# A change to a kernel

A Trainium2 kernel in raw Bass. Each change is traced through the code before it is run; then its result is given, and at the end why.

## The inputs

From the reference program:

~~~python
D_MODEL = 1024
BATCH = 1
SEQ = 256
DEPTH = 2
N_A_LAYERS = DEPTH // 2
N_B_LAYERS = DEPTH - N_A_LAYERS
MLSTM_HEADS = 4
MLSTM_INNER = 2 * D_MODEL
MLSTM_HEAD_DIM = MLSTM_INNER // MLSTM_HEADS
CONV_WIDTH = 4
MLSTM_CHUNK = 128
ATTN_HEADS = 16
ATTN_HEAD_DIM = D_MODEL // ATTN_HEADS
MOBA_BLOCK = 256
MOBA_TOPK = 3
MOBA_QCHUNK = 32
N_EXPERTS = 16
N_GROUPS = 4
EXPERTS_PER_GROUP = N_EXPERTS // N_GROUPS
MOE_TOPK = 2
D_FF_EXPERT = 512
MOE_ROW_BLOCK = 256
DEEPNORM_ALPHA = (2.0 * DEPTH) ** 0.25
DEEPNORM_BETA = (8.0 * DEPTH) ** -0.25
LN_EPS = 1e-5
N_MOD_PER_LAYER = 6
D_FF = 2816
FFN_RESID = 0.5
EPS = 1e-6
GM_WIDTH = 512
GM_GROUPS = 4
GM_GROUP_DIM = GM_WIDTH // GM_GROUPS
GM_CHUNK = 128
MLA_HEADS = 8
MLA_Q_RANK = 384
MLA_KV_RANK = 256
MLA_NOPE = 64
MLA_ROPE = 32
MLA_QK_DIM = MLA_NOPE + MLA_ROPE
MLA_V = 64
MLA_WIDTH = MLA_HEADS * MLA_V
ROPE_THETA = 10000.0
Q_BLOCK = 128
SSD_HEADS = 8
SSD_HEAD_DIM = 64
SSD_INNER = SSD_HEADS * SSD_HEAD_DIM
SSD_GROUPS = 2
def setup_inputs(seed=0):
    out = dict(first_inputs(seed))
    for name, value in second_inputs(seed + 1).items():
        if name != "x":
            out[name + "_2"] = value
    return out
def setup_inputs(seed=0):
    import zlib
    import numpy as np
    out = dict(_drawn_inputs(seed))
    spreads = {}
    factors = {'a_gn_g': 8.0,
     'a_skip': 8.0,
     'gm_v_norm_2': 7.39,
     'mla_q_norm_2': 8.0,
     'mla_kv_norm_2': 5.56,
     'mla_q_gain_2': 8.0,
     'mla_k_gain_2': 8.0,
     'ssd_conv_b_2': 3.019}
    for name, (base, spread) in spreads.items():
        noise = np.random.default_rng([zlib.crc32(name.encode()), seed]).standard_normal(out[name].shape)
        drawn = base * np.exp(spread * noise) if base else spread * noise
        out[name] = __import__('jax').numpy.asarray(drawn.astype(out[name].dtype))
    for name, factor in factors.items():
        out[name] = (out[name] * factor).astype(out[name].dtype)
    return out
~~~

## The kernel

This version passes the check below. Parts that the changes do not touch are left out, as marked.

~~~python
from contextlib import ExitStack
import numpy as np
import concourse.bass as bass
from concourse import mybir
F32 = mybir.dt.float32
F32R = mybir.dt.float32r
I32 = mybir.dt.int32
ALU = mybir.AluOpType
ACT = mybir.ActivationFunctionType
AX = mybir.AxisListType
P = 128
T = 256
TT = T // P
D = 1024
DC = D // P
DEPTH = 2
# ... lines 17 to 29 left out
NE = 16
# ... lines 31 to 66 left out
PAIRS = NE // 2
# ... lines 68 to 86 left out
        self.sem, self.seen = sem, {}
    def upto(self, who, n=1):
        self.seen[who] = self.seen.get(who, 0) + n
        return self.seen[who]
def build(nc, A, out):
    ctx = ExitStack()
    with ctx:
        def sb(name, shape, dt=F32):
            return ctx.enter_context(nc.sbuf_tensor(name, shape, dt))
        def sem(name):
            return ctx.enter_context(nc.semaphore(name))
        wring = sb("wring", [P, WSLOTS, WCOLS])
        with nc.sbuf_tensor("Xt", [P, TT, D], F32) as Xt:
            pass
        X = sb("X", [P, DC, T])
        H = sb("H", [P, DC, T])
        with nc.sbuf_tensor("H2", [P, DC, T], F32) as H2:
            pass
        x_hi = sb("x_hi", [P, DC, T])
        with nc.sbuf_tensor("ada_parts", [P, DC * T], F32) as ada_parts:
            pass
        x_lo = sb("x_lo", [P, DC, T])
        with nc.sbuf_tensor("SQ", [P, DC, T], F32) as SQ:
            pass
        sq_lo = sb("sq_lo", [P, DC, T])
        pcol = sb("pcol", [P, 4, P])
        ident = sb("ident", [P, P])
# ... lines 114 to 119 left out
        over_flag = sb("over_flag", [1, DEPTH], I32)
        mods = sb("mods", [P, 112])
        lnv = sb("lnv", [P, 6, DC])
# ... lines 123 to 125 left out
        wr = sb("wr", [P, DC, NE])
# ... lines 127 to 141 left out
        nrm = sb("nrm", [P, 2, T])
        sm = sb("sm", [P, 540])
        with nc.sbuf_tensor("arena", [P, 18904], F32) as arena:
            pass
        with ExitStack() as overlay:
            def part(name, shape):
                return overlay.enter_context(nc.sbuf_tensor(name, shape, F32))
# ... lines 149 to 165 left out
        yacc = [ctx.enter_context(nc.psum_tensor(f"yacc{i}", [P, 512], F32)) for i in range(4)]
        def ysum(m):
            return yacc[m // 2][:, (m % 2) * T:(m % 2 + 1) * T]
        def view(off, *shape, parts=P):
            n = int(np.prod(shape))
            v = arena[0:parts, off:off + n]
            if len(shape) == 2:
                return v.rearrange("p (a b) -> p a b", a=shape[0])
            if len(shape) == 3:
                return v.rearrange("p (a b c) -> p a b c", a=shape[0], b=shape[1])
            return v
# ... lines 177 to 205 left out
        h_ready = Signal(sem("h_ready"))
        h2_ready = Signal(sem("h2_ready"))
# ... lines 208 to 240 left out
        w_hi_ready, w_lo_ready = ([sem(f"{name}_{part}_ready") for name in ("gate", "up", "down")]
# ... lines 242 to 248 left out
        wt_hi_ready, wt_lo_ready = sem("wt_hi_ready"), sem("wt_lo_ready")
        x_hi_ready, x_lo_ready = Signal(sem("x_hi_ready")), Signal(sem("x_lo_ready"))
# ... lines 251 to 257 stand in the diff
        scattered = sem("scattered")
        over_landed, over_filled, over_moved, over_up, over_silu, over_scaled, over_hid, over_down = (
            [sem(f"over_{what}{l}") for l in range(DEPTH)]
            for what in ("landed", "filled", "moved", "up", "silu", "scaled", "hid", "down"))
# ... lines 262 to 289 left out
        def bank_of(name):
            return bank[uses[name] % 4]
        def full(name):
            k = uses[name]
            return bank_full[k % 4], k // 4 + 1
        def drained(name):
            k = uses[name]
            return bank_drained[k % 4], k // 4 + 1
# ... lines 298 to 359 left out
        adar = [ada_parts[:, 512 * (i + 1):512 * (i + 2)] for i in range(2)]
# ... lines 361 to 367 stand in the diff
        hidT = view(3328, FE // P, P)
        tok_hi, tok_lo = (t[:, :, :].rearrange("p k t -> p (k t)").rearrange("p (i k c) -> p i k c", i=TT, k=DC)
# ... lines 370 to 372 left out
        slots4 = w_hi[:, 1, 2, 2 * T:4 * T].rearrange("p (i e s) -> p i e s", i=TT, e=4)
# ... lines 374 to 422 left out
        def _(pe):
            mm = nc.tensor.matmul
            def fill(name):
                k = len(uses)
                uses[name] = k
                if k >= 4:
                    pe.wait_ge(bank_drained[k % 4], k // 4)
                return bank[k % 4]
            def filled(name, ins):
                ins.then_inc(bank_full[uses[name] % 4], 1)
# ... lines 433 to 464 left out
            def out_product(l, q, hf, m):
# ... lines 466 to 469 left out
                for a in range(2):
# ... lines 471 to 474 left out
                    for i in range(TT):
                        for n, (x, w) in enumerate(((x_hi, w_hi), (x_hi, w_lo), (x_lo, w_hi))):
                            last = mm(yacc[2 * hf + i][:, :], x[:, k, i * P:(i + 1) * P].bitcast(F32R),
                                      w[:, a, :].bitcast(F32R), start=(k == n == 0), stop=(k == DC - 1 and n == 2),
                                      skip_group_check=True)
# ... lines 480 to 482 left out
            def column_sums(name, src, n, fresh=None, moved=None):
                b = fill(name)
                for k in range(n):
                    if fresh is not None:
                        pe.wait_ge(fresh.sem, fresh.upto("pe"))
                    if moved is not None:
                        pe.wait_ge(*drained(f"{moved}{k}"))
# ... lines 490 to 506 left out
            def ada_unit(n):
                w = weights(f"ada{n}")[:, 0:DC * 512].rearrange("p (k n) -> p k n", k=DC)
                b = fill(f"ada{n}")
                for k in range(DC):
                    g = 32 * (k % 4)
                    last = mm(b[g:g + 32, :], cT[:, k, :], w[:, k, :], start=(k < 4), stop=(k >= DC - 4),
                              skip_group_check=True)
# ... lines 514 to 640 left out
            def layer_norm(tag):
                column_sums(f"{tag}.mean", X, DC, sum_ready)
                column_sums(f"{tag}.var", SQ, DC, squared)
            def turn_tokens():
                pe.wait_ge(x_ready.sem, x_ready.upto("pe", DC))
                for n in range(4):
                    hf, i = divmod(n, 2)
                    b = fill(f"xt{n}")
                    for m in range(4):
                        last = nc.tensor.transpose(b[:, m * P:(m + 1) * P], X[:, 4 * hf + m, i * P:(i + 1) * P], ident[:, :])
                    filled(f"xt{n}", last)
                    full_drained[f"xt{n}"] = drained(f"xt{n}")
# ... lines 653 to 670 left out
            def swiglu(tag):
# ... lines 672 to 674 left out
                def up(i, j, fresh=False):
                    for g in range(2):
# ... lines 677 to 681 left out
                        def whole(c, start, stop):
                            return mm(b[:, :], r(w_hi[:, j % 2, g, c * HB:(c + 1) * HB]),
                                      r(h_split[:, c, :, :].rearrange("p a t -> p (a t)")), start=start, stop=stop,
                                      skip_group_check=True)
# ... lines 686 to 732 left out
                for s in range(STEPS):
                    tags.append(f"{tag}.{s}")
# ... lines 735 to 755 stand in the diff
                    for j in range(i + 1):
                        last = mm(b[:, i * NE:(i + 1) * NE], upper[:, j, i * P:(i + 1) * P], mask_t[:, j, :],
                                  start=(j == 0), stop=(j == i))
# ... lines 759 to 772 stand in the diff
                    pe.wait_ge(gated_ready, PAIRS * l + p + 1)
                    b = fill(f"moe{l}.S{p}")
                    for j in range(TT):
                        nc.tensor.transpose(b[:, j * P:(j + 1) * P],
                                            slots4[:, j, 2 * (p % 2):2 * (p % 2) + 2, :].rearrange("p e s -> p (e s)"), ident[:, :])
                    for j in range(TT):
# ... lines 779 to 786 stand in the diff
                turn_slots(0)
                pe.wait_ge(over_summed, l + 1)
                b = fill(f"over{l}")
                filled(f"over{l}", mm(b[0:1, 0:1], sm[:, 264:265], ones[:, 0:1], start=True, stop=True))
# ... lines 791 to 802 left out
                def scatter(p):
                    for step in ("S", "d0", "d1"):
                        pe.wait_ge(*drained(f"moe{l}.{step}{p}"))
                    for m in range(DC):
                        if p == PAIRS - 1 and m and m % 2 == 0:
                            last.then_inc(part_scattered, 1)
                        for n, part in enumerate((ye_hi, ye_lo)):
                            last = mm(ysum(m), part[:, m * P:(m + 1) * P].bitcast(F32R), S_e[p % 2].bitcast(F32R),
                                      start=(p == n == 0 and m % 2 == 0), stop=(p == PAIRS - 1 and n == 1 and m % 2 == 1),
                                      skip_group_check=True)
                    last.then_inc(scattered, 1)
                for p in range(PAIRS):
                    if p % 2 == 0:
                        for n in range(4):
                            pe.wait_ge(*drained(f"moe{l}.xg{p // 2}.{n}"))
                    x = XG[:, :, (p % 2) * P:(p % 2 + 1) * P]
# ... lines 819 to 824 stand in the diff
                        pe.wait_ge(slots_ready, PAIRS // 2 * l + (p + 1) // 2 + 1)
                        gather((p + 1) // 2)
                    pe.wait_ge(*drained(f"moe{l}.u{p}"))
                    b = fill(f"moe{l}.hT{p}")
                    for c in range(FE // P):
                        last = nc.tensor.transpose(b[:, c * P:(c + 1) * P], hide[:, c * P:(c + 1) * P], ident[:, :])
# ... lines 831 to 834 left out
                    pe.wait_ge(*drained(f"moe{l}.hT{p}"))
                    for n in range(2):
                        halves(f"moe{l}.d{n}{p}", hidT, FE // P, w, slice(n * 512, (n + 1) * 512))
                scatter(PAIRS - 1)
# ... lines 839 to 846 stand in the diff
                for k in last_uses:
                    pe.wait_ge(bank_drained[k % 4], k // 4 + 1)
                for i in range(TT):
                    last = nc.tensor.transpose(bank[0][0:NE, i * P:(i + 1) * P],
                                               gate_o[:, i, :], ident[:, :])
# ... lines 852 to 861 left out
                with pe.Fori(0, NE) as e:
                    pe.wait_ge(over_landed[l], e * 48 + 48)
                    for n in range(blocks):
# ... lines 865 to 870 left out
                        for m in range(DC):
                            last = mm(ysum(m), wd[:, n, m * P:(m + 1) * P], hid_o, start=False, stop=False,
                                      skip_group_check=True)
# ... lines 874 to 905 left out
            def moba():
                for n in range(2):
                    w = weights(f"bv{n}")[:, 0:DC * 512].rearrange("p (k n) -> p k n", k=DC)
                    for i in range(TT):
                        b = fill(f"bv{n}.{i}")
                        for k in range(DC):
                            if n == i == 0:
                                pe.wait_ge(h2_ready.sem, h2_ready.upto("pe"))
# ... lines 914 to 1125 left out
        def _(act):
            f = nc.scalar.activation
            def evac(name, dst, src=None, func=ACT.Copy, last=True, **kw):
                act.wait_ge(*full(name))
                ins = f(dst, bank_of(name)[0:dst.shape[0], 0:T] if src is None else src, func, **kw)
                if last:
                    ins.then_inc(drain_sem(name), 1)
# ... lines 1133 to 1151 left out
            def high(phase, q):
# ... lines 1153 to 1160 left out
                f(part_tile(0, phase, q).bitcast(F32R), raw_tile(phase, q), ACT.Copy).then_inc(wt_hi_ready, 1)
            for k in range(DC):
                act.wait_ge(h_ready.sem, h_ready.upto("act"))
                f(x_hi[:, k, :].bitcast(F32R), H[:, k, :], ACT.Copy).then_inc(x_hi_ready.sem, 1)
# ... lines 1165 to 1215 left out
            def squares(fresh, moved=None):
                for k in range(DC):
                    if moved is None:
                        act.wait_ge(fresh.sem, fresh.upto("act"))
                    else:
                        act.wait_ge(*drained(f"{moved}{k}"))
                    f(SQ[:, k, :], X[:, k, :], ACT.Square).then_inc(squared.sem, 1)
            def layer_norm(tag, outs):
                squares(centered)
                evac(f"{tag}.var", nrm[:, 0, :], func=ACT.Sqrt, scale=1.0 / D, bias=eps_ln[:, :])
                for n, (dst, ready) in enumerate(outs):
                    for k in range(DC):
                        act.wait_ge(normed.sem, normed.upto("act"))
                        offset = lnv[:, 2 * n + 1, k:k + 1] if dst is not X else vec("ln_b", (2 * DEPTH - 1) * DC + k)
                        f(dst[:, k, :], dst[:, k, :], ACT.Identity, bias=offset).then_inc(ready.sem, 1)
# ... lines 1231 to 1237 left out
                f(x_std, x_ss, ACT.Sqrt, scale=1.0 / D, bias=eps_rms[:, :]).then_inc(std_ready.sem, 1)
            def scale_rows():
# ... lines 1240 to 1253 stand in the diff
                        name = f"moe{l}.xg{q}.{n}"
                        evac(name, XG[:, 2 * n:2 * n + 2, :].rearrange("p k s -> p (k s)"), bank_of(name)[:, :])
# ... lines 1256 to 1261 stand in the diff
                    for n in range(2):
# ... lines 1263 to 1270 stand in the diff
                    for e in range(0, NE, 2):
                        act.wait_ge(over_filled[l], e // 2 + 2)
                        f(gbc[:, e:e + 2, :].rearrange("p a t -> p (a t)"), bank[0][:, :], ACT.Copy) \
                            .then_inc(over_moved[l], 1)
                    with act.Fori(0, NE) as e:
                        for n in range(FE // HB):
                            act.wait_ge(over_up[l], e * (FE // HB) + n + 1)
                            f(sg_o, bank[1][:, 0:T], ACT.Silu).then_inc(over_silu[l], 1)
            def swiglu(tag, n, gain, l, phase):
                k0, d0, u0 = uses[f"{tag}.0"], n * STEPS, tags.index(f"{tag}.0")
                def high(i, j, part):
                    u = u0 + j
                    act.wait_ge(w_landed[u % WSLOTS], i * 48 + 48 * (u // WSLOTS + 1))
                    f(w_hi[:, j % 2, part, :].bitcast(F32R), wring[:, u % WSLOTS, part * DC * HB:(part + 1) * DC * HB],
                      ACT.Copy).then_inc(w_hi_ready[part], 1)
                def step(i, j, ahead=2):
                    first = isinstance(i, int) and i == j == 0
                    for g in range(2):
# ... lines 1289 to 1292 left out
                        f(right[:, g, :], bank[k % 4][:, T:2 * T], ACT.Copy).then_inc(right_ready, 1)
# ... lines 1294 to 1306 left out
                for kk in range(DC // 2):
                    act.wait_ge(*full(f"{tag}.x{kk}"))
# ... lines 1309 to 1364 left out
            act.wait_ge(*full("xt3"))
# ... lines 1366 to 1368 left out
            for l in range(DEPTH):
# ... lines 1370 to 1374 left out
                for k in range(DC):
# ... lines 1376 to 1379 left out
                    f(x_hi[:, k, :].bitcast(F32R), H[:, k, :], ACT.Copy).then_inc(x_hi_ready.sem, 1)
# ... lines 1381 to 1491 left out
        def _(dve):
            v = nc.vector
            tt, ts, stt = v.tensor_tensor, v.tensor_scalar, v.scalar_tensor_tensor
            steps = [0]
            def link(ins):
                ins.then_inc(dve_steps, 1)
                steps[0] += 1
                dve.wait_ge(dve_steps, steps[0])
            def moved(name, ins):
                ins.then_inc(drain_sem(name), 1)
            def rows(ap, n):
                return ap.unsqueeze(1).broadcast_to([ap.shape[0], n, ap.shape[1]])
            def each(ap, n):
                return ap.unsqueeze(2).broadcast_to([ap.shape[0], ap.shape[1], n])
# ... lines 1506 to 1582 left out
            def log1p_exp(e, u, d, z):
# ... lines 1584 to 1586 left out
                ts(z, d, 0.0, None, ALU.is_equal).then_inc(plus_one.sem, 1)
# ... lines 1588 to 1597 left out
            stt(lrow[7], lrow[1], -1.0, lrow[1], ALU.mult, ALU.max).then_inc(abs_ready.sem, 1)
# ... lines 1599 to 1602 left out
            tt(lrow[3], lrow[0], lrow[4], ALU.subtract).then_inc(stab_ready.sem, 1)
# ... lines 1604 to 1607 left out
            def mlstm_num(h):
                dve.wait_ge(*full(f"den{h}"))
# ... lines 1610 to 1615 left out
                for a in range(2):
                    name = f"num{h}.{a}"
                    dve.wait_ge(*full(name))
                    moved(name, tt(hm[:, 2 * a:2 * a + 2, :], bank_of(name)[:, :].rearrange("p (a t) -> p a t", a=2),
                                   rows(den_s, 2), ALU.mult))
                dve.wait_ge(*full(f"gmean{h}"))
                moved(f"gmean{h}", ts(nrm[:, 1, :], bank_of(f"gmean{h}")[:, 0:T], -1.0 / DH, None, ALU.mult))
                dve.wait_ge(*drained(f"gmean{h}"))
                tt(hm, hm, rows(nrm[:, 1, :], DHC), ALU.add).then_inc(hc_ready.sem, 1)
# ... lines 1625 to 1636 left out
            for h in range(NH):
# ... lines 1638 to 1643 left out
                for i in range(TT):
                    dve.wait_ge(*full(f"v{h}.{i}"))
# ... lines 1646 to 1648 left out
                dve.wait_ge(*full(f"mbc{h}"))
# ... lines 1650 to 1653 left out
                dve.wait_ge(*full(f"mS{h}"))
# ... lines 1655 to 1660 left out
            def layer_norm(tag, layer, s, outs=()):
# ... lines 1662 to 1672 left out
                for m in range(DC):
# ... lines 1674 to 1679 left out
                    else:
                        dve.wait_ge(scattered, PAIRS * (layer + 1))
                    stt(X[:, m, :], ysum(m), mod(layer, s, 2, m), X[:, m, :], ALU.mult, ALU.add) \
                        .then_inc(sum_ready.sem, 1)
                dve.wait_ge(*full(f"{tag}.mean"))
                moved(f"{tag}.mean", ts(nrm[:, 1, :], bank_of(f"{tag}.mean")[:, 0:T], -1.0 / D, None, ALU.mult))
                dve.wait_ge(*drained(f"{tag}.mean"))
                for m in range(DC):
                    tt(X[:, m, :], X[:, m, :], nrm[:, 1, :], ALU.add).then_inc(centered.sem, 1)
                dve.wait_ge(*drained(f"{tag}.var"))
                link(v.reciprocal(nrm[:, 0, :], nrm[:, 0, :]))
                if not outs:
                    for m in range(DC):
                        stt(X[:, m, :], X[:, m, :], g[:, m:m + 1], nrm[:, 0, :], ALU.mult, ALU.mult).then_inc(normed.sem, 1)
                    normed.upto("dve", DC)
                    return
                for n, (dst, _, _, ready) in enumerate(outs):
                    for m in range(DC):
                        stt(dst[:, m, :], X[:, m, :], lnv[:, 2 * n, m:m + 1], nrm[:, 0, :], ALU.mult, ALU.mult) \
# ... lines 1699 to 1724 stand in the diff
                link(tt(e, e, each(tot, NE), ALU.mult))
                link(tt(selp, e, rows(brb[:, :], TT), ALU.add))
                s4 = s3(200, TT * NGRP, EPG)
                pairs = s3(232, 6, TT * NGRP)
                for n, (i, j) in enumerate([(i, j) for i in range(EPG) for j in range(i + 1, EPG)]):
# ... lines 1730 to 1743 left out
                first_best(selp, top, o1, rank16[:, :], NE)
                link(stt(sm[:, 200:232], sm[:, 304:336], 2 * NEG, sm[:, 200:232], ALU.mult, ALU.add))
                first_best(selp, top, o2, rank16[:, :], NE)
                tt(sm[:, 304:336], sm[:, 304:336], sm[:, 336:368], ALU.add).then_inc(route_ready.sem, 1)
                dve.wait_ge(route_ready.sem, route_ready.upto("dve"))
                link(tt(gate, e, o1, ALU.mult))
# ... lines 1750 to 1755 stand in the diff
                dve.wait_ge(*drained(f"rank{l}"))
            def by_slots(table, e, n):
                return table[:, :, e:e + n].unsqueeze(3).broadcast_to([P, TT, n, SLOTS])
            def fill_slots(l, q):
                numbers = slot_no[:, :].unsqueeze(1).unsqueeze(1).broadcast_to([P, TT, 4, SLOTS])
                tt(slots4.bitcast(F32R), numbers, by_slots(number_t, 4 * q, 4), ALU.is_equal).then_inc(slots_ready, 1)
            def weigh_slots(l, p):
# ... lines 1763 to 1770 stand in the diff
                tt(gate_o, gate_t, over, ALU.mult)
                v.tensor_reduce(sm[:, 264:265], sm[:, 232:264], AX.X, ALU.add).then_inc(over_summed, 1)
                dve.wait_ge(*full(f"over{l}"))
                moved(f"over{l}", v.tensor_copy(sm[0:1, 265:266], bank_of(f"over{l}")[0:1, 0:1]))
                dve.wait_ge(*drained(f"over{l}"))
                ts(over_flag[0:1, l:l + 1], sm[0:1, 265:266], 0.5, None, ALU.is_gt).then_inc(flagged, 1)
                def turned(p):
                    name = f"moe{l}.S{p}"
                    dve.wait_ge(*full(name))
                    v.tensor_copy(S_e[p % 2].bitcast(F32R), bank_of(name)[:, 0:T])
# ... lines 1781 to 1791 stand in the diff
                    moved(f"moe{l}.u{p}",
                          stt(hide.rearrange("p (k c) -> p c k", k=FE // P),
                              bank_of(f"moe{l}.u{p}")[:, :].rearrange("p (c k) -> p c k", k=FE // P), slot_gate[p % 2],
                              sge.rearrange("p (c k) -> p c k", k=FE // P), ALU.mult, ALU.mult))
                    if p < PAIRS - 1:
                        turned(p + 1)
                    for n in range(2):
                        name = f"moe{l}.d{n}{p}"
# ... lines 1800 to 1807 stand in the diff
                    with dve.Fori(0, NE) as e:
# ... lines 1809 to 1814 left out
                    dve.wait_ge(over_down[l], NE * blocks)
            def swiglu(tag, n, gain, l, ahead):
                k0, d0, u0 = uses[f"{tag}.0"], n * STEPS, tags.index(f"{tag}.0")
                def low(i, j, part):
                    dve.wait_ge(w_hi_ready[part], i * BODY + (d0 + j + 1))
                    tt(w_lo[:, j % 2, part, :].bitcast(F32R),
                       wring[:, (u0 + j) % WSLOTS, part * DC * HB:(part + 1) * DC * HB], w_hi[:, j % 2, part, :],
                       ALU.subtract).then_inc(w_lo_ready[part], 1)
# ... lines 1823 to 1874 left out
            def attention(tag, heads, score):
# ... lines 1876 to 1878 left out
                def scores(h):
                    name, c, S = f"{tag}.s{h}", 64 + 8 * (h % 2), Ss[h % 2]
                    dve.wait_ge(*full(name))
# ... lines 1882 to 1886 left out
                    ts(sm[:, c:c + 2], sm[:, c + 4:c + 6], -1.0, None, ALU.mult).then_inc(score_ready.sem, 1)
                def normed(h):
# ... lines 1889 to 1892 left out
                    ts(E[:, 1, :], E[:, 1, :], sm[:, c + 7:c + 8], None, ALU.mult).then_inc(prob_ready.sem, 1)
# ... lines 1894 to 1898 left out
            def rotary_angles():
                two_pi = 2 * np.pi
                c1 = 6.28125
                c2 = float(np.float32(np.round((two_pi - c1) * 2.0 ** 22) / 2.0 ** 22))
                c3 = float(np.float32(two_pi - c1 - c2))
                magic = 1.5 * 2.0 ** 23
                dve.wait_ge(small_landed, 16 * N_SMALL)
                link(v.tensor_copy(posf[:, :], posi[:, :]))
                ang, sn, cs = sm[:, 500:532], trig[:, 1, :, :].rearrange("p i d -> p (i d)"), trig[:, 0, :, :].rearrange("p i d -> p (i d)")
                for i in range(TT):
                    last = ts(ang[:, i * HR:(i + 1) * HR], invf[:, :], posf[:, i:i + 1], None, ALU.mult)
                link(last)
                link(ts(cs, ang, 1.0 / two_pi, magic, ALU.mult, ALU.add))
                link(ts(cs, cs, magic, None, ALU.subtract))
                for c in (c1, c2, c3):
                    link(stt(ang, cs, -c, ang, ALU.mult, ALU.add))
                lim = 3.1415925
                link(ts(sn, ang, lim, -lim, ALU.min, ALU.max))
                link(ts(cs, ang, np.pi / 2, None, ALU.add))
# ... lines 1918 to 1934 stand in the diff
                swiglu(*halves[n], True)
            def half_step(n):
# ... lines 1937 to 1939 left out
                for y in range(4):
# ... lines 1941 to 1946 left out
                    stt(x, yacc[y][:, :], 0.5, x, ALU.mult, ALU.add).then_inc(xt_ready, 1)
            ffn_weights(0)
            for l in range(DEPTH):
# ... lines 1950 to 1952 left out
                for k in range(DC):
                    kk, a = divmod(k, 2)
                    name = f"mx{l}.x{kk}"
                    dve.wait_ge(*full(name))
# ... lines 1957 to 1983 left out
                dve.wait_ge(*full(f"{t}dt"))
# ... lines 1985 to 1988 left out
                stt(a8, x8, -1.0, x8, ALU.mult, ALU.max).then_inc(abs_ready.sem, 1)
# ... lines 1990 to 1994 left out
                for n, src in enumerate((Qt, Kt)):
                    ss = sm[:, 96 + 16 * n:112 + 16 * n]
                    if n:
                        dve.wait_ge(*full(f"{t}wT"))
# ... lines 1999 to 2001 left out
                    v.tensor_reduce(ss, qksq.rearrange("p (h d) -> p h d", d=QK), AX.X, ALU.add).then_inc(qkstd_ready.sem, 1)
# ... lines 2003 to 2027 left out
                for g in range(GMG):
                    dve.wait_ge(*full(f"{t}sp{g}"))
# ... lines 2030 to 2036 left out
                for i in range(TT):
                    dve.wait_ge(*full(f"{t}xs{i}"))
# ... lines 2039 to 2041 left out
                for g in range(SG):
                    dve.wait_ge(*full(f"{t}cb{g}"))
# ... lines 2044 to 2052 left out
                def output(c):
                    name = f"{t}y{2 * c}"
                    dve.wait_ge(*full(name))
# ... lines 2056 to 2079 left out
                for n in range(NB):
# ... lines 2081 to 2087 left out
                    for m in range(DC):
                        name, gate = f"{t}br{n}.{m}", sig[n % 2][:, m, :]
                        dve.wait_ge(*full(name))
# ... lines 2091 to 2104 left out
                def add_out(hf):
                    for i in range(TT):
                        dve.wait_ge(o_summed, DC * l + 4 * (hf + 1))
                        x = Xt[:, i, hf * 512:(hf + 1) * 512]
                        tt(x, yacc[2 * hf + i][:, :], x, ALU.add).then_inc(xt_ready, 1)
# ... lines 2110 to 2117 left out
        def _(sp):
# ... lines 2119 to 2161 left out
            def moe(l):
                assert nxt[0] == moe_first[l][0]
# ... lines 2164 to 2169 stand in the diff
                            sp.wait_ge(*moe_first[l][1][n])
                        elif n < MOE_SLOTS:
                            sp.wait_ge(*arena_left[l][n - WSLOTS])
                        else:
                            sp.wait_ge(*moe_unit_used(l, n - MOE_SLOTS))
                        src, e = mats[m // 2], 2 * p + m % 2
# ... lines 2176 to 2183 stand in the diff
                        for n, src in enumerate(mats_over):
                            sp.dma_start(wring[:, n, 0:D * FE // P].rearrange("p (k n) -> p k n", k=src.shape[2]),
                                         src[:, one, :, :].rearrange("p e k n -> p (e k) n")) \
                                .then_inc(over_landed[l], 16)
                    expert(slice(0, 1))
                    with sp.Fori(1, NE) as e:
                        sp.wait_ge(over_down[l], e * (FE // HB))
                        expert(bass.ds(e, 1))
                    sp.wait_ge(over_down[l], NE * (FE // HB))
# ... lines 2193 to 2202 left out
            for n in range(2 * DI // 512):
                load(f"a_w_in{n}", (A["a_w_in"][0][:, n * 512:(n + 1) * 512], DC))
                if n == 2:
                    with nc.allow_non_contiguous_dma(reason="small tables"):
                        sp.dma_start(wif[:, :, :], A["a_w_if"][0].rearrange("(k p) n -> p k n", p=P)).then_inc(small_landed, 16)
                        sp.dma_start(bif[:, :], A["a_b_if"].rearrange("o (g h) -> h (o g)", h=NH)).then_inc(small_landed, 16)
                        sp.dma_start(wr[:, :, :], A["moe_w_router"].rearrange("(k p) n -> p k n", p=P)).then_inc(small_landed, 16)
# ... lines 2210 to 2259 left out
            for n in range(4):
                hf, i = divmod(n, 2)
                sp.wait_ge(*x_piece(3 * DEPTH, n))
# ... lines 2263 to 2266 left out
        def _(pool):
            g = nc.gpsimd
            n_steps = [0]
            def link(ins):
                ins.then_inc(pool_steps, 1)
                n_steps[0] += 1
                pool.wait_ge(pool_steps, n_steps[0])
# ... lines 2274 to 2291 left out
            g.affine_select(out=ident[:, :], in_=ident[:, :], compare_op=ALU.not_equal, fill=1.0, base=0,
# ... lines 2293 to 2296 left out
            g.affine_select(out=alibi[:, :, :], in_=alibi[:, :, :], compare_op=ALU.is_ge, fill=NEG, **r_less_c)
# ... lines 2298 to 2310 stand in the diff
                    pool.wait_ge(wt_hi_ready, first + q + 1)
                    g.tensor_tensor(part_tile(1, f"mix{l}", q).bitcast(F32R), raw_tile(f"mix{l}", q),
                                    part_tile(0, f"mix{l}", q), ALU.subtract).then_inc(wt_lo_ready, 1)
# ... lines 2314 to 2334 left out
~~~

## The check

Each version is built for the chip and then run in the instruction-level simulator with its race detector on. The run must end, and the outputs must be finite and agree with the reference within bounds. A version can fail by a data race, a semaphore race, a deadlock, NaN or inf, wrong values, a read of memory that it has not written, or a refusal by the build. The simulator fills memory that was never written with NaN and refuses most reads of bytes that still belong to an earlier tile.

## Change 1, to the kernel above

~~~diff
--- before.py
+++ after.py
@@ -251,7 +251,9 @@
         y_hi_ready, y_lo_ready = Signal(sem("y_hi_ready")), Signal(sem("y_lo_ready"))
         slots_ready = sem("slots_ready")
         gated_ready = sem("gated_ready")
+        tok_turned = sem("tok_turned")
         tok_split = sem("tok_split")
+        tok_lowered = sem("tok_lowered")
         ye_ready = sem("ye_ready")
         over_summed = sem("over_summed")
         flagged = sem("flagged")
@@ -361,7 +363,6 @@
         hm = H2[:, 0:DHC, :]
         hsq = H2[:, DHC:2 * DHC, :]
         XG = view(0, DC, 2 * P)
-        Htok = view(0, TT, DC, P)
         slot_g = view(2048, TT, 2, SLOTS)
         sge = view(2304, FE)
         hide = view(2816, FE)
@@ -735,21 +736,26 @@
                     freed.append((w_lo_ready[2], d0 + s + 1))
                 down_done.upto("base", STEPS)
             def routing(l):
+                def turn_tokens(k):
+                    for i in range(TT):
+                        last = nc.tensor.transpose(yacc[TT * (k // 4) + i][:, (k % 4) * P:(k % 4 + 1) * P],
+                                                   H[:, k, i * P:(i + 1) * P], ident[:, :])
+                        if k % 4 == 3:
+                            last.then_inc(tok_turned, 1)
                 b = fill(f"logits{l}")
+                for k in range(DC):
+                    pe.wait_ge(h_ready.sem, h_ready.upto("pe"))
+                    last = mm(b[0:NE, 0:T], wr[:, k, :], H[:, k, :], start=(k == 0), stop=(k == DC - 1))
+                    if k < 4:
+                        turn_tokens(k)
+                filled(f"logits{l}", last)
+                for k in range(4, DC):
+                    turn_tokens(k)
+                pe.wait_ge(*drained(f"logits{l}"))
+                b = fill(f"logT{l}")
                 for i in range(TT):
-                    for k in range(DC):
-                        if i == 0:
-                            pe.wait_ge(h_ready.sem, h_ready.upto("pe"))
-                        last = mm(b[:, i * NE:(i + 1) * NE], H[:, k, i * P:(i + 1) * P], wr[:, k, :],
-                                  start=(k == 0), stop=(k == DC - 1))
-                filled(f"logits{l}", last)
-                for n in range(2 * TT):
-                    i, half = divmod(n, 2)
-                    b = fill(f"ht{l}.{n}")
-                    for c in range(4):
-                        last = nc.tensor.transpose(b[:, c * P:(c + 1) * P], H[:, 4 * half + c, i * P:(i + 1) * P],
-                                                   ident[:, :])
-                    filled(f"ht{l}.{n}", last)
+                    last = nc.tensor.transpose(b[:, i * NE:(i + 1) * NE], nrm[0:NE, 1, i * P:(i + 1) * P], ident[0:NE, 0:NE])
+                filled(f"logT{l}", last)
                 pe.wait_ge(route_ready.sem, route_ready.upto("pe"))
                 b = fill(f"rank{l}")
                 for i in range(TT):
@@ -759,14 +765,28 @@
                 filled(f"rank{l}", last)
             def moe(l):
                 def gather(q):
+                    def tile(k, n, part):
+                        b = bank_of(f"moe{l}.xg{q}.{k // 2}")
+                        for i in range(TT):
+                            last = mm(b[:, (k % 2) * T:(k % 2 + 1) * T], part[:, i, k, :].bitcast(F32R),
+                                      slots4[:, i, :, :].rearrange("p e s -> p (e s)").bitcast(F32R),
+                                      start=(n == i == 0), stop=(n == 1 and i == TT - 1), skip_group_check=True)
+                        return last
+                    if q == 0:
+                        for k in range(DC):
+                            if k % 2 == 0:
+                                fill(f"moe{l}.xg{q}.{k // 2}")
+                            tile(k, 0, tok_hi)
                     for k in range(DC):
                         name = f"moe{l}.xg{q}.{k // 2}"
-                        b = fill(name) if k % 2 == 0 else bank_of(name)
-                        for n, part in enumerate((tok_hi, tok_lo)):
-                            for i in range(TT):
-                                last = mm(b[:, (k % 2) * T:(k % 2 + 1) * T], part[:, i, k, :].bitcast(F32R),
-                                          slots4[:, i, :, :].rearrange("p e s -> p (e s)").bitcast(F32R),
-                                          start=(n == i == 0), stop=(n == 1 and i == TT - 1))
+                        if q == 0:
+                            if k % 4 == 0:
+                                pe.wait_ge(tok_lowered, 2 * TT * l + TT * (k // 4 + 1))
+                        else:
+                            if k % 2 == 0:
+                                fill(name)
+                            tile(k, 0, tok_hi)
+                        last = tile(k, 1, tok_lo)
                         if k % 2:
                             filled(name, last)
                 def turn_slots(p):
@@ -779,8 +799,6 @@
                         last = mm(b[:, T:T + 1], slot_g[:, j, :, :].rearrange("p e s -> p (e s)"), ones[:, 0:1],
                                   start=(j == 0), stop=(j == TT - 1))
                     filled(f"moe{l}.S{p}", last)
-                for n in range(2 * TT):
-                    pe.wait_ge(*drained(f"ht{l}.{n}"))
                 pe.wait_ge(tok_split, 2 * TT * (l + 1))
                 pe.wait_ge(slots_ready, PAIRS // 2 * l + 1)
                 gather(0)
@@ -819,6 +837,9 @@
                     for n, step in enumerate(("g", "u")):
                         w = [unit(p, 2 * n + e, DC) for e in range(2)]
                         halves(f"moe{l}.{step}{p}", x, DC, w, slice(0, FE))
+                    if p == PAIRS // 2:
+                        pe.wait_ge(flagged, l + 1)
+                        flag = pe.value_load(over_flag[0:1, l:l + 1], min_val=0, max_val=1)
                     if p:
                         scatter(p - 1)
                     if p % 2 and p < PAIRS - 1:
@@ -839,8 +860,6 @@
                 for j in range(WSLOTS):
                     freed[j - WSLOTS] = moe_unit_used(l, range(j, PAIRS * PAIR_UNITS, MOE_SLOTS)[-1])
                 last_uses = sorted(uses.values())[-4:]
-                pe.wait_ge(flagged, l + 1)
-                flag = pe.value_load(over_flag[0:1, l:l + 1], min_val=0, max_val=1)
                 with pe.If(flag > 0):
                     general(l, last_uses)
             def general(l, last_uses):
@@ -1240,14 +1259,13 @@
                 act.wait_ge(rows_scaled.sem, rows_scaled.upto("act"))
                 f(row_scale, yacc[0][:, 0:T], ACT.Copy).then_inc(rbc_ready.sem, 1)
             def routing(l):
-                act.wait_ge(*drained(f"logits{l}"))
+                act.wait_ge(*drained(f"logT{l}"))
                 f(sm[:, 32:64], sm[:, 32:64], ACT.Exp).then_inc(router_exp.sem, 1)
                 for n in range(2 * TT):
-                    i, half = divmod(n, 2)
-                    half_row = slice(half * (P // 2), (half + 1) * (P // 2))
-                    b = bank_of(f"ht{l}.{n}")[:, :].rearrange("p (c k) -> p k c", k=DC)
-                    evac(f"ht{l}.{n}", Htok[:, i, :, half_row], b, last=False)
-                    evac(f"ht{l}.{n}", tok_hi[:, i, :, half_row].bitcast(F32R), b)
+                    half, i = divmod(n, TT)
+                    act.wait_ge(tok_turned, 2 * TT * l + n + 1)
+                    f(tok_hi[:, i, :, half * (P // 2):(half + 1) * (P // 2)].bitcast(F32R),
+                      yacc[n][:, :].rearrange("p (c k) -> p k c", k=DC), ACT.Copy).then_inc(tok_split, 1)
             def moe(l):
                 def gathered(q):
                     for n in range(4):
@@ -1256,6 +1274,9 @@
                 gathered(0)
                 for p in range(PAIRS):
                     evac(f"moe{l}.g{p}", sge, bank_of(f"moe{l}.g{p}")[:, :], ACT.Silu)
+                    if p == PAIRS // 2:
+                        act.wait_ge(flagged, l + 1)
+                        flag = act.value_load(over_flag[0:1, l:l + 1], min_val=0, max_val=1)
                     if p % 2 and p < PAIRS - 1:
                         gathered((p + 1) // 2)
                     evac(f"moe{l}.hT{p}", hidT.rearrange("p k s -> p (k s)"), bank_of(f"moe{l}.hT{p}")[:, :])
@@ -1263,8 +1284,6 @@
                         name = f"moe{l}.d{n}{p}"
                         act.wait_ge(*full(name))
                         f(ye_hi[:, n * 512:(n + 1) * 512].bitcast(F32R), bank_of(name)[:, :], ACT.Copy).then_inc(ye_ready, 1)
-                act.wait_ge(flagged, l + 1)
-                flag = act.value_load(over_flag[0:1, l:l + 1], min_val=0, max_val=1)
                 with act.If(flag > 0):
                     act.wait_ge(over_filled[l], 1)
                     f(gT, bank[0][0:NE, 0:T], ACT.Copy).then_inc(over_moved[l], 1)
@@ -1699,26 +1718,36 @@
                             .then_inc(normed.sem, 1)
                     ready.upto("dve", DC)
                 dve.wait_ge(normed.sem, normed.upto("dve", DC * len(outs)))
-                for m in range(DC):
-                    last = stt(X[:, m, :], X[:, m, :], lnv[:, 4, m:m + 1], nrm[:, 0, :], ALU.mult, ALU.mult)
-                link(last)
-                for m in range(DC):
-                    last = ts(X[:, m, :], X[:, m, :], lnv[:, 5, m:m + 1], None, ALU.add)
-                link(last)
+                def residual():
+                    for m in range(DC):
+                        last = stt(X[:, m, :], X[:, m, :], lnv[:, 4, m:m + 1], nrm[:, 0, :], ALU.mult, ALU.mult)
+                    link(last)
+                    for m in range(DC):
+                        last = ts(X[:, m, :], X[:, m, :], lnv[:, 5, m:m + 1], None, ALU.add)
+                    link(last)
+                return residual
             def modulation(layer, s):
                 return (layer * 2 + s) * 3 * DC, ((layer * 2 + s) * 3 + 1) * DC
             def token_rstd():
                 dve.wait_ge(std_ready.sem, std_ready.upto("dve"))
                 v.reciprocal(x_rstd, x_std).then_inc(rstd_ready.sem, 1)
+            def tokens_low(l, n):
+                half, i = divmod(n, TT)
+                half_row = slice(half * (P // 2), (half + 1) * (P // 2))
+                dve.wait_ge(tok_split, 2 * TT * l + n + 1)
+                tt(tok_lo[:, i, :, half_row].bitcast(F32R), yacc[n][:, :].rearrange("p (c k) -> p k c", k=DC),
+                   tok_hi[:, i, :, half_row], ALU.subtract).then_inc(tok_lowered, 1)
             def routing(l):
                 def s3(a, n, m):
                     return sm[:, a:a + n * m].rearrange("p (n m) -> p n m", n=n)
                 gate, e, selp = s3(0, TT, NE), s3(32, TT, NE), s3(200, TT, NE)
                 top, tot = sm[:, 192:194], sm[:, 194:196]
                 dve.wait_ge(*full(f"logits{l}"))
-                b = bank_of(f"logits{l}")[:, 0:TT * NE].rearrange("p (n m) -> p n m", n=TT)
+                moved(f"logits{l}", v.tensor_copy(nrm[0:NE, 1, :], bank_of(f"logits{l}")[0:NE, 0:T]))
+                dve.wait_ge(*full(f"logT{l}"))
+                b = bank_of(f"logT{l}")[:, 0:TT * NE].rearrange("p (n m) -> p n m", n=TT)
                 link(v.tensor_reduce(top, b, AX.X, ALU.max))
-                moved(f"logits{l}", tt(e, b, each(top, NE), ALU.subtract))
+                moved(f"logT{l}", tt(e, b, each(top, NE), ALU.subtract))
                 dve.wait_ge(router_exp.sem, router_exp.upto("dve"))
                 link(v.tensor_reduce(tot, e, AX.X, ALU.add))
                 link(v.reciprocal(tot, tot))
@@ -1750,6 +1779,7 @@
                 link(v.tensor_reduce(tot, gate, AX.X, ALU.add))
                 link(v.reciprocal(tot, tot))
                 link(tt(gate, gate, each(tot, NE), ALU.mult))
+                tokens_low(l, 0)
                 dve.wait_ge(*full(f"rank{l}"))
                 b = bank_of(f"rank{l}")[:, 0:TT * NE].rearrange("p (n m) -> p n m", n=TT)
                 moved(f"rank{l}", tt(number_t, mask_t, b, ALU.mult))
@@ -1763,8 +1793,10 @@
                 dve.wait_ge(slots_ready, PAIRS // 2 * l + p // 2 + 1)
                 tt(slot_g, slots4[:, :, 2 * (p % 2):2 * (p % 2) + 2, :], by_slots(gate_t, 2 * p, 2), ALU.mult) \
                     .then_inc(gated_ready, 1)
-            def moe(l):
+            def moe(l, later):
                 fill_slots(l, 0)
+                for n in range(1, 2 * TT):
+                    tokens_low(l, n)
                 weigh_slots(l, 0)
                 over = sm[:, 232:264].rearrange("p (n m) -> p n m", n=TT)
                 link(ts(over, number_t, SLOTS + 0.5, None, ALU.is_gt))
@@ -1781,11 +1813,16 @@
                     moved(name, v.tensor_copy(slot_gate[p % 2], bank_of(name)[:, T:T + 1]))
                 turned(0)
                 for p in range(PAIRS):
+                    if p == PAIRS // 2:
+                        dve.wait_ge(flagged, l + 1)
+                        flag = dve.value_load(over_flag[0:1, l:l + 1], min_val=0, max_val=1)
                     if p < PAIRS - 1:
                         dve.wait_ge(*full(f"moe{l}.S{p}"))
                         if p % 2:
                             fill_slots(l, (p + 1) // 2)
                         weigh_slots(l, p + 1)
+                    if p == 0:
+                        later()
                     dve.wait_ge(*drained(f"moe{l}.S{p}"))
                     dve.wait_ge(*drained(f"moe{l}.g{p}"))
                     dve.wait_ge(*full(f"moe{l}.u{p}"))
@@ -1800,8 +1837,6 @@
                         dve.wait_ge(ye_ready, 2 * PAIRS * l + 2 * p + n + 1)
                         moved(name, tt(ye_lo[:, n * 512:(n + 1) * 512].bitcast(F32R), bank_of(name)[:, :],
                                        ye_hi[:, n * 512:(n + 1) * 512], ALU.subtract))
-                dve.wait_ge(flagged, l + 1)
-                flag = dve.value_load(over_flag[0:1, l:l + 1], min_val=0, max_val=1)
                 with dve.If(flag > 0):
                     blocks = FE // HB
                     dve.wait_ge(over_moved[l], NE // 2 + 1)
@@ -1918,17 +1953,19 @@
                 link(ts(ang, cs, np.pi, None, ALU.is_gt))
                 link(stt(cs, ang, -two_pi, cs, ALU.mult, ALU.add))
                 ts(cs, cs, lim, -lim, ALU.min, ALU.max).then_inc(rope_in.sem, 1)
-            layer_norm("ln00", 0, 0, [(H, *modulation(0, 1), h_ready)])
+            residual = layer_norm("ln00", 0, 0, [(H, *modulation(0, 1), h_ready)])
             routing(0)
-            rotary_angles()
-            moe(0)
+            def residual_and_angles():
+                residual()
+                rotary_angles()
+            moe(0, residual_and_angles)
             kv_shift = DEPTH * 6 * DC
-            layer_norm("ln01", 0, 1, [(H2, kv_shift, kv_shift + DC, h2_ready), (H, *modulation(1, 0), h_ready)])
+            layer_norm("ln01", 0, 1, [(H2, kv_shift, kv_shift + DC, h2_ready), (H, *modulation(1, 0), h_ready)])()
             attention("moba", AH, lambda h, dst, b, i, n: stt(dst, alibi[:, i, 0:n], 2.0 ** (-8.0 * (h + 1) / AH), b,
                                                               ALU.mult, ALU.add))
-            layer_norm("ln10", 1, 0, [(H, *modulation(1, 1), h_ready)])
+            residual = layer_norm("ln10", 1, 0, [(H, *modulation(1, 1), h_ready)])
             routing(1)
-            moe(1)
+            moe(1, residual)
             layer_norm("ln11", 1, 1)
             halves = [(f"f{i + 1}{l}", 2 * l + i, f"ffn{i + 1}", l) for l in range(DEPTH) for i in range(2)]
             def ffn_weights(n):
@@ -2164,6 +2201,9 @@
                 mats = [A[f"moe_w_{name}"][l].rearrange("e (p k) n -> p e k n", p=P) for name in ("gate", "up", "down")]
                 mats_over = [A[f"moe_w_{name}"][l].rearrange("e (k p) n -> p e k n", p=P) for name in ("gate", "up", "down")]
                 for p in range(PAIRS):
+                    if p == PAIRS // 2:
+                        sp.wait_ge(flagged, l + 1)
+                        flag = sp.value_load(over_flag[0:1, l:l + 1], min_val=0, max_val=1)
                     for m in range(PAIR_UNITS):
                         n = PAIR_UNITS * p + m
                         if n < WSLOTS:
@@ -2176,8 +2216,6 @@
                         sp.dma_start(moe_slot(l, n).rearrange("p (k n) -> p k n", k=src.shape[2]),
                                      src[:, e:e + 1, :, :].rearrange("p e k n -> p (e k) n")) \
                             .then_inc(moe_landed[n % MOE_SLOTS], 16)
-                sp.wait_ge(flagged, l + 1)
-                flag = sp.value_load(over_flag[0:1, l:l + 1], min_val=0, max_val=1)
                 with sp.If(flag > 0):
                     sp.wait_ge(*moe_unit_used(l, PAIRS * PAIR_UNITS - 1))
                     def expert(one):
@@ -2298,13 +2336,6 @@
             g.iota(slot_no[:, :], pattern=[[1, SLOTS]], base=1, channel_multiplier=0,
                    allow_small_or_imprecise_dtypes=True).then_inc(consts_made, 1)
             for l in range(DEPTH):
-                for n in range(2 * TT):
-                    i, half = divmod(n, 2)
-                    half_row = slice(half * (P // 2), (half + 1) * (P // 2))
-                    pool.wait_ge(*drained(f"ht{l}.{n}"))
-                    g.tensor_tensor(tok_lo[:, i, :, half_row].bitcast(F32R), Htok[:, i, :, half_row],
-                                    tok_hi[:, i, :, half_row], ALU.subtract).then_inc(tok_split, 1)
-            for l in range(DEPTH):
                 first, tiles = split[f"mix{l}"]
                 pool.wait_ge(down_done.sem, (2 * l + 1) * STEPS - 1)
                 for q in range(len(tiles)):
~~~

### Trace

1. Hunks in order.
- New semaphores `tok_turned`, `tok_lowered`.
- `Htok` view dropped.
- PE routing: logits built transposed in `b[0:NE, 0:T]`; tokens transposed into `yacc[0..3]`; new bank use `logT`, sourced from `nrm[0:NE, 1, :]`.
- PE `gather`: for `q == 0`, all `tok_hi` products first, then the `tok_lo` products, with waits on `tok_lowered`; the waits on `ht` are gone.
- PE, ACT, DVE and SP: the wait on `flagged` and the `value_load` move to `p == PAIRS // 2`.
- ACT routing: Exp waits on `logT`; `tok_hi` is written from `yacc[n]`, incrementing `tok_split`.
- DVE: `residual` deferred into `moe` at `p == 0` together with `rotary_angles`; `tokens_low` writes `tok_lo`; logits copied to `nrm`.
- Pool: the `tok_lo` loop is removed.

2. Transposed logits. `mm(b[0:NE, 0:T], wr[:, k, :], H[:, k, :], ...)` has K=128, 16 output partitions and 256 fp32 columns, so one bank. DVE copies it into `nrm[0:NE, 1, :]` and increments the drain semaphore. PE waits on `drained(f"logits{l}")`, then transposes `[16,128]` blocks with `ident[0:NE, 0:NE]` into `[128,16]`. Shapes agree: two blocks at columns 0:16 and 16:32. Does the copy destroy data still wanted? `nrm[:, 1, :]` held the negated mean, last used by the `centered` adds. Those adds feed the squares and the variance that DVE waits on before `h_ready`. The deferred residual needs only `nrm[:, 0, :]`, which the copy leaves alone.

3. Tokens through `yacc`. For k=3, i=0 finishes `yacc[0]` (`tok_turned` 1) and i=1 finishes `yacc[1]` (2); k=7 finishes `yacc[2]` and `yacc[3]` (3, 4). ACT for n=0 waits for 1 and reads `yacc[0]`; for n=3 it waits for 4 and reads `yacc[3]`. In layer 1 the base is 4. `half, i = divmod(n, TT)` gives n=2 as half 1, i 0, which matches `TT * (k // 4) + i` = 2.
Could two engines meet in one bank? DVE reads `yacc[n]` after `tok_split` reaches n+1, by which point ACT has completed n and works on another bank. PE has moved past the bank whose last transpose signalled. Earlier `ysum` reads by DVE precede `sum_ready`, hence `h_ready`. The banks stay apart.

4. Is `yacc` free when `scatter` starts on it? `gather(0)` waits on `tok_lowered` up to `4*l + 4`, and each such increment comes after the DVE read, itself after the ACT read. `scatter(0)` is later on PE. The wait `pe.wait_ge(tok_lowered, 2 * TT * l + TT * (k // 4 + 1))` closes this.

5. Could that wait starve? PE needs `tok_split` 4, which ACT supplies after the Exp. It needs `slots_ready`, which DVE gives in `fill_slots(l, 0)` before `tokens_low` 1 to 3. DVE's `tokens_low(l, 0)` needs only `tok_split` 1. Bank uses run logits, logT, rank, xg0 to xg3, and the first three are drained by DVE before `moe`. No cycle there.

6. `gather(0)` inside a bank, with real numbers. For q=0 the first loop takes k=0: `fill` gives bank B, then `tile(0, 0, tok_hi)` issues i=0 with `start=(n == i == 0)` true into columns 0:256 and i=1 with start false, added. Next k=1, same bank, `tile(1, 0, tok_hi)`: i=0 again has start true, into columns 256:512. Does this second start harm columns 0:256?
The Trainium skill's PSUM page states that a `first_mm` matmul clears the written bits over the whole 2 KiB bank on the quadrants it writes, not just its own columns, leaving the data in place. Both outputs span all 128 partitions, so the bits of columns 0:256 are now clear while the hi sum still sits there.

7. Then the second loop. k=0, after `tok_lowered` reaches 2: `tile(0, 1, tok_lo)` issues n=1, i=0, so start is false. The bits of columns 0:256 are clear, so this matmul overwrites the hi sum with `tok_lo[:, 0, 0]` times the slots and sets the bits; i=1 adds to that. Columns 0:256 end as the lo part only. For k=1 the bits of 256:512 are still set by its hi pass, so lo adds onto hi correctly.
The same happens for k=2,3 in the next bank, k=4,5, and k=6,7: the even chunk loses its hi part and the odd chunk is right.

8. Does anything restore it? Between the two loops PE issues only waits, and no other engine writes these banks. The old order ran all four matmuls of k=0 before the start of k=1, so the clear came after the sum was finished. For q ≥ 1 the new code keeps that order: `tile(k, 0, tok_hi)` then `tile(k, 1, tok_lo)` for one k. Only q=0 is hit. `skip_group_check=True` was added on these matmuls, so a check on open groups is bypassed. `scatter` shows the careful form, with its start limited to `m % 2 == 0`.

9. Size of the damage. `evac(... XG ...)` copies these banks for pairs 0 and 1, experts 0 to 3. Four of eight 128-wide chunks of every gathered token hold only the residue of the rounding to F32R. The gate and up products of those experts are then taken on about half the input, in both layers. The values stay finite, and any token routed to experts 0 to 3 gets a clearly wrong output.

10. Flag moves. `flagged` is raised by DVE before `turned(0)`, so waits at p=4 are met on every engine; each engine loads its own register before its `If`. These look sound.

11. Deferred residual and angles. `X` is next read by the following `layer_norm`, after `later()` on DVE. `rope_in` is now raised inside `moe` at p=0, after `turned(0)`, which needs ACT to drain xg0 first (S0 reuses its bank). If ACT waited on `rope_in` before its `moe(0)`, a cycle would result; ACT's calling lines are left out, so this stays open. The arrays behind `tok_lo` are also defined in unprinted lines.

12. Weighing. The clear of the written bits in `gather(0)` occurs on every schedule, raises no error, and yields finite wrong numbers. The `rope_in` order would stop the run earlier, but no printed line supports it. The forecast is wrong values, from the second start in each xg bank of the first gather.

Verdict before the run: it gives wrong values (chance of passing: 4 in 100).

### Result

The version failed with a data race.

~~~text
RaceCondition: Single-core race (core 0)
READ(sq_lo) without proper synchronization with prior op WRITE(sq_lo) which is DVE instruction #352, but this READ is only synchronized with DVE instructions through #351.
Prior Instruction I-15153 : DVE TensorTensor wait:S[tok_split]>=3 out=[dt.float32r@sq_lo_set+64:[[2048, 128], [128, 8], [1, 64]]] in=[dt.float32@yacc2_set:[[512, 128], [1, 8], [8, 64]], dt.float32@x_hi_set+64:[[2048, 128], [128, 8], [1, 64]]] op=AluOpType.subtract  update:S[tok_lowered]++1
Current Instruction I-2091 :  PE Matmult wait:S[tok_lowered]>=2 out=[dt.float32@bank0_set:[[512, 128], [1, 256]]] in=[dt.float32r@w_hi_set+5632:[[6144, 128], [1, 256]], dt.float32r@sq_lo_set:[[2048, 128], [1, 128]]] start_tensor_calc=False stop_tensor_calc=False tile_size=(128, 128) tile_position=(0, 0) 
~~~

## Trying a fix

PE Matmult I-2091 waits for `tok_lowered` >= 2 and reads `sq_lo` columns 0:128, `tok_lo[:, 0, 0, :]`. DVE I-15153, `tokens_low(0, 2)`, writes from column 64: eight runs of 64, stride 128. It is the third increment, so 2 does not cover it. Cause: "p (c k) -> p k c" puts one yacc half's features into one 64-wide half of every chunk `k`; no chunk is finished by two calls. The added `TT * (k // 4 + 1)` treats halves as chunk ranges. Each layer's lo pass needs `2 * TT * (l + 1)` before chunk 0, while the hi pass may still run first. Separately, steps 6 to 8 found the odd chunk's start clearing the even chunk's written bits; that start and stop are limited as in `scatter`.

~~~diff
--- before.py
+++ after.py
@@ -771,5 +771,6 @@
                             last = mm(b[:, (k % 2) * T:(k % 2 + 1) * T], part[:, i, k, :].bitcast(F32R),
                                       slots4[:, i, :, :].rearrange("p e s -> p (e s)").bitcast(F32R),
-                                      start=(n == i == 0), stop=(n == 1 and i == TT - 1), skip_group_check=True)
+                                      start=(n == i == 0 and k % 2 == 0),
+                                      stop=(n == 1 and i == TT - 1 and k % 2 == 1), skip_group_check=True)
                         return last
                     if q == 0:
@@ -781,6 +782,6 @@
                         name = f"moe{l}.xg{q}.{k // 2}"
                         if q == 0:
-                            if k % 4 == 0:
-                                pe.wait_ge(tok_lowered, 2 * TT * l + TT * (k // 4 + 1))
+                            if k == 0:
+                                pe.wait_ge(tok_lowered, 2 * TT * (l + 1))
                         else:
                             if k % 2 == 0:
~~~

The counts 4 and 8 cover all four DVE writes of each layer before any lo read, and DVE makes them without waiting on the gather. One start per bank lets the odd chunk overwrite clear bits and keeps both hi sums for the lo pass. The remaining risk is the order of `rope_in` against ACT's first gather in lines left out, which could deadlock; a pass is likelier. Chance of passing: 86 in 100.

The patched version passed the check.

The passing run confirms the two hunks together; neither was run alone, and no run was on a chip. The wait cures the race. It gives up starting the lo products at a count of 2, an overlap that was never sound; a wait of 3 would cover the `i` = 0 tiles. The order of `rope_in` in left-out lines caused no deadlock in this run.

## Why change 1 failed

The rule comes from the code and the message: a read must wait for every write of the bytes it reads. Before the change `pe.wait_ge(tok_split, 2 * TT * (l + 1))` supplied that, because Pool raised `tok_split` after each write of `tok_lo`. The change gave `tok_split` to the writes of `tok_hi`, so only `tok_lowered` guards `tok_lo`.

On a chip the fault would do harm too: the Trainium skill's architecture page says that engines run in parallel and synchronize only through semaphores, so PE can take old bytes from columns 64:128.

The trace in hindsight. Step 7 failed: "k=0, after `tok_lowered` reaches 2" took the count as sufficient and looked only at the start flag. The count suffices only if half 0 of the features serves `k` 0 to 3, which the step did not test. Its claim that the odd chunk is right is false for k=1 and 3: their `tok_lo` tiles are read under the same wait of 2. Step 3 had already decoded n=2 as half 1, i 0; setting `tok_lo[:, i, :, half_row]` beside `part[:, i, k, :]` would have shown that every `k` needs both halves. Steps 4 and 5 used the same wait for bank reuse and deadlock, never for the data it guards.

The clear found in steps 6 to 8 follows from the Trainium skill's PSUM page, but its wrong values were never seen, since the race stopped the version first. The patched version does not have it: `start=(n == i == 0 and k % 2 == 0)` starts each bank once per gather, and the odd chunk's first matmul overwrites where its bits are clear.

Step 12 put that fault first. A race met at the first `tok_lo` matmul is reported before any output is compared.

To carry over. When one wait is split into staged counts, list for each stage which slice each increment has written and compare it with the full slice that the waiting read takes, especially where a rearrange interleaves the axis that the stages seem to divide.
